# A change to a kernel

A Trainium2 kernel in raw Bass for eight cores. Each change is traced through the code before it is run; then its result is given, and at the end why.

## The inputs

From the reference program:

~~~python
D_MODEL = 1024
BATCH = 16
SEQ = 256
DEPTH = 2
DEC_BATCH = 8
DEC_SEQ = 1024
PAST_LEN = 512
GRID_W = 64
N_EVEN = (DEPTH + 1) // 2
N_ODD = DEPTH // 2
D_MIX = D_MODEL
D_FF = 4 * D_MODEL
EPS = 1e-6
GLA_HEADS = 4
GLA_DK_HEAD = (D_MODEL // 2) // GLA_HEADS
GLA_DV_HEAD = (3 * D_MODEL // 4) // GLA_HEADS
GLA_DK = GLA_HEADS * GLA_DK_HEAD
GLA_DV = GLA_HEADS * GLA_DV_HEAD
GLA_LOWRANK = 16
GLA_TAU = 16.0
GLA_CHUNK = 64
FNET_WIDTH = D_MIX - GLA_DV
FNET_GROUPS = 4
FNET_GROUP_DIM = FNET_WIDTH // FNET_GROUPS
EV_SIZES = (GLA_DK, GLA_DK, GLA_DV, GLA_DV, GLA_LOWRANK, GLA_LOWRANK, FNET_WIDTH)
EV_IN = sum(EV_SIZES)
GMLP_WIDTH = D_MIX // 2
GMLP_GROUPS = 4
GMLP_GROUP_DIM = GMLP_WIDTH // GMLP_GROUPS
GMLP_CHUNK = 128
CONV_WIDTH = D_MIX - GMLP_WIDTH
CONV_K = 3
OD_SIZES = (2 * GMLP_WIDTH, CONV_WIDTH, CONV_WIDTH, CONV_WIDTH)
OD_IN = sum(OD_SIZES)
N_MOD = 6
kernel_name = "hybrid_diffusion_gla_fnet_gmlp_shortconv_step"
def setup_inputs(seed: int = 0) -> dict:
    key = jax.random.key(seed)
    ks = iter(jax.random.split(key, 40))
    nrm = lambda shape, s: jax.random.normal(next(ks), shape, jnp.float32) * s
    D = D_MODEL
    st_shape = (DEC_BATCH, N_EVEN, GLA_HEADS, GLA_DK_HEAD, GLA_DV_HEAD)
    return {
        "x_prompt": nrm((BATCH, SEQ, D), 1.0),
        "x_sample": nrm((DEC_BATCH, DEC_SEQ, D), 1.0),
        "state_gla_fwd": nrm(st_shape, 0.5),
        "state_gla_bwd": nrm(st_shape, 0.5),
        "c": nrm((DEC_BATCH, D), 1.0),
        "c_ctx": nrm((D,), 1.0),
        "ada_w": nrm((DEPTH, D, N_MOD * D), 0.5 * D ** -0.5),
        "ada_b": nrm((DEPTH, N_MOD * D), 0.02),
        "norm_mix_g": 1.0 + nrm((DEPTH, D), 0.02),
        "norm_ffn_g": 1.0 + nrm((DEPTH, D), 0.02),
        "ffn_w1": nrm((DEPTH, D, D_FF), D ** -0.5),
        "ffn_w2": nrm((DEPTH, D_FF, D), D_FF ** -0.5),
        "ev_w_in": nrm((N_EVEN, D, EV_IN), D ** -0.5),
        "ev_w_out": nrm((N_EVEN, D_MIX, D), D_MIX ** -0.5),
        "gla_w2_f": nrm((N_EVEN, GLA_LOWRANK, GLA_DK), GLA_LOWRANK ** -0.5),
        "gla_b2_f": nrm((N_EVEN, GLA_DK), 0.5),
        "gla_w2_b": nrm((N_EVEN, GLA_LOWRANK, GLA_DK), GLA_LOWRANK ** -0.5),
        "gla_b2_b": nrm((N_EVEN, GLA_DK), 0.5),
        "gla_norm_g": 1.0 + nrm((N_EVEN, GLA_DV_HEAD), 0.02),
        "od_w_in": nrm((N_ODD, D, OD_IN), D ** -0.5),
        "od_w_out": nrm((N_ODD, D_MIX, D), D_MIX ** -0.5),
        "gmlp_ws": nrm((N_ODD, GMLP_GROUPS, GMLP_CHUNK, GMLP_CHUNK), GMLP_CHUNK ** -0.5),
        "gmlp_b": 1.0 + nrm((N_ODD, GMLP_GROUPS, GMLP_CHUNK), 0.02),
        "conv_w": nrm((N_ODD, CONV_K, CONV_WIDTH), CONV_K ** -0.5),
        "final_norm_g": 1.0 + nrm((D,), 0.02),
    }
~~~

## The kernel

This version passes the check below. Parts that the changes do not touch are left out, as marked.

~~~python
import contextlib
import numpy as np
import concourse.bass as bass
import concourse.mybir as mybir
from concourse.bass_utils import run_bass_kernel_spmd
F32 = mybir.dt.float32
BF16 = mybir.dt.bfloat16
AF = mybir.ActivationFunctionType
ALU = mybir.AluOpType
NCORES = 8
D = 1024
NSLOT = 3
# ... lines 13 to 15 left out
MO = (2, 0, 1)
# ... lines 17 to 64 left out
        self.at = {k: (i + 1) * step for i, k in enumerate(order or [])}
    def done(self, key):
        self.count += self.step
        if self.fixed:
            assert self.at[key] == self.count, (key, self.at[key], self.count)
        else:
            assert key not in self.at, key
            self.at[key] = self.count
        return self.sem, self.step
# ... lines 74 to 78 left out
    def wait_ge(self, event, key):
        value = event.at[key]
        if self.passed.get(event, 0) >= value:
            return
        if self.due:
            self.engine.wait_ge(*self.due)
        self.passed[event] = value
        self.due = (event.sem, value)
# ... lines 87 to 95 left out
def build():
# ... lines 97 to 125 left out
    with contextlib.ExitStack() as es:
        def sb(name, shape, dt=F32):
            return es.enter_context(nc.sbuf_tensor("sb_" + name, list(shape), dt))
        def event(name, order=None, step=1):
            return Event(nc, es, name, order, step)
# ... lines 131 to 252 left out
        for k, (stage, first, each) in enumerate((
                (0, 12, 1), (0, 20, 1), (1, 8, 1), (1, 16, 1), (2, 0, 2), (2, 4, 2), (2, 8, 2), (3, 0, 2), (3, 4, 2),
                (3, 8, 2), (4, 0, 1), (4, 8, 1), (4, 16, 1), (5, 0, 1))):
            for n in range(8):
                g = first + n // each
                at = (stage, g) if stage in (2, 3, 6, 7) or g < 24 else (stage + 1, g - 24)
                SUMS_AT.setdefault(at, []).append((k, n))
        SUMS = [(k, n) for k in HALVES for n in range(8)]
# ... lines 261 to 263 left out
        NG = 24
# ... lines 265 to 287 left out
        GATE_LAST = 24
# ... lines 289 to 295 left out
        EARLY = {it: FILL[2 * it:2 * it + 1] for it in range(NG)}
        LATER = {it: FILL[2 * it + 1:2 * it + 2] for it in range(NG)}
        EARLY[24], LATER[24] = DFT[0:4], DFT[4:6]
        EARLY[25], LATER[25] = [], [("tr", 8), ("tr", 9), DFT[6], ("tr", 10), ("tr", 11)]
        EARLY[26], LATER[26] = DFT[7:8], [("out", 2, 0), ("out", 2, 1)]
        EARLY[27], LATER[27] = [("out", 2, 2), ("out", 2, 3)], [("tr", 2), ("tr", 3), ("out", 2, 4)]
        EARLY[28], LATER[28] = [("tr", 4), ("tr", 5), ("out", 2, 5)], [("out", 2, 6), ("tr", 0), ("tr", 1), ("out", 2, 7)]
# ... lines 303 to 306 left out
        def norm_step(l, e):
# ... lines 308 to 314 stand in the diff
        SQ0 = [(0, m, c) for m in MO for c in range(8)]
        SQ1 = []
        for n in range(1, 5):
            if n % 2 or n == 4:
# ... lines 319 to 325 stand in the diff
        def context(n, m):
            return (n, m) == (1, MO[0])
        RING = [u for u in SQ1 if not direct(*u[:3]) and not context(*u[:2])]
        sq_at = {u: i for i, u in enumerate(RING)}
        def last_add(n, m, part=0):
            return [u for u in ADDS if u[:2] == (n, m) and u[3] == part][-1]
        def root_tile(n, m):
            return ntm[0] if (n, m) == (4, LASTB) else rstd
        def sq_tile(n, m, c, part):
            if direct(n, m, c):
                return hT[:, c - 4 if m == LASTB else 4 + MO.index(m), 0:512]
# ... lines 337 to 339 left out
        def sum_tile(n, m):
            if (n, m) == (4, LASTB):
# ... lines 342 to 355 left out
        d_ns = [[landing("d_ns%d_%d" % (k, d), range(4)) for d in range(2)] for k in range(2)]
# ... lines 357 to 363 stand in the diff
        UNITS = ([(m, unit) for m in MO[:2] for unit in range(1, 12)] + [(m, unit) for m in MO[:2] for unit in (12, 13)] +
                 [(LASTB, unit) for unit in range(1, 14)])
# ... lines 366 to 372 left out
        TR = [u[1] for it in range(NG + 5) for u in EARLY[it] + LATER[it] if u[0] == "tr"] + [6, 7]
        a_tr = event("a_tr", TR)
        a_gs, a_gl = event("a_gs", [u[1:] for u in DFT[:4]]), event("a_gl", range(2))
        PRE = [("lr", MO[1]), ("fin", MO[1], 0), ("fin", MO[1], 1)] + [("sg", 4 * MO[1] + k) for k in range(4)]
        partial = {u: slots[0][:, i * 1024:(i + 1) * 1024].bitcast(F32) for i, u in enumerate(PRE)}
        a_pre, v_sa = event("a_pre", PRE), event("v_sa", [u[1] for u in PRE if u[0] == "sg"])
        MORE = PRE[0:3]
        v_more = event("v_more", MORE)
        W1G = [(l, hf, b, m, oc) for l in range(2) for hf in range(2) for b in range(2) for m in MO for oc in range(8)]
# ... lines 382 to 403 left out
        v_gl = event("v_gl", [(c2, i) for c2 in range(2) for i in range(2)])
# ... lines 405 to 414 stand in the diff
            RES += [second_key(l, hf, *u) for hf in range(2) for u in SECOND(l, hf)]
        v_res = event("v_res", RES)
        v_nt = event("v_nt", [(n, m, c) for n in range(1, 4) for m in MO for c in range(8)])
        v_sqr = event("v_sqr", W1G)
        v_gc = event("v_gc", [(m, oc) for m in MO for oc in range(4)])
# ... lines 420 to 428 stand in the diff
        p_sx = event("p_sx", [(G, blk) for G in GS if SORD[G % 6] >= 4 for blk in range(2)])
        t_ck, t_cb, t_pre, t_more = event("t_ck"), event("t_cb"), event("t_pre"), event("t_more")
        t_st, t_ada, t_lr, t_fin, t_sg, t_xcs, t_q, t_k, t_v, t_a, t_b, t_tr, t_u, t_sc, t_o = (
            event("t_" + nm) for nm in ("st", "ada", "lr", "fin", "sg", "xcs", "q", "k", "v", "a", "b", "tr", "u", "sc", "o"))
        t_og, t_dft, t_out, t_w1, t_w2, t_gbc, t_z, t_gu, t_gv, t_gm = (
            event("t_" + nm) for nm in ("og", "dft", "out", "w1", "w2", "gbc", "z", "gu", "gv", "gm"))
        PE, ACT, DVE, POOL, SP = (Queue(e) for e in (nc.tensor, nc.scalar, nc.vector, nc.gpsimd, nc.sync))
        psum = {}
        slot_end = {}
        class Banks:
            def __init__(self, banks):
                self.banks = banks
                self.n = 0
            def take(self, key, event_, done_key):
                bank = self.banks[self.n % len(self.banks)]
                self.n += 1
                if bank in emptied:
                    PE.wait_ge(*emptied[bank])
                emptied[bank] = (event_, done_key)
                psum[key] = psf[bank]
                return psum[key]
        emptied = {}
        main, aux = Banks(range(6)), Banks((6, 7))
        quick, carry = Banks(range(4)), Banks((4, 5))
        NORM_AT = {18: ((0, 0), (0, 1), (0, 2)), 19: ((0, 3), (0, 4), (0, 5)), 20: ((0, 6), (0, 7)),
# ... lines 454 to 461 stand in the diff
            return d_x[m][c // 4], "x"
# ... lines 463 to 466 left out
        def tensor_program():
            mm = nc.tensor.matmul
            def stat0(m, c):
                if c == 0:
                    aux.take(("st", 0, m), a_ln, (0, m, 0))
                PE.wait_ge(a_sq, (0, m, c))
                i = SQ0.index((0, m, c)) % 8
                PE(mm(psum["st", 0, m][:], onesb[:], B[:, i * 512:(i + 1) * 512], start=c == 0, stop=c == 7)).then_inc(*t_st.done((0, m, c)))
            def stat(n, m, part=0):
                ps = aux.take(("st", n, m, part), a_ln, (n, m, part))
                cs = cols(n, m, 7, part)
                PE.wait_ge(p_ac, last_add(n, m, part))
                i = PE(mm(ps[:, cs], onesb[:], sum_tile(n, m)[:, cs], start=True, stop=not direct(n, m, 7)))
                for c in range(8):
                    if direct(n, m, c):
                        PE.wait_ge(a_sq, (n, m, c, part))
                        i = PE(mm(ps[:, cs], onesb[:], sq_tile(n, m, c, part)[:, cs], start=False, stop=c == 7))
                i.then_inc(*t_st.done((n, m, part)))
# ... lines 485 to 512 left out
            for i in range(4):
                ps = main.take(("cb", i), a_cb, i)
                PE(mm(ps[:], onesb[0:1, :], srow[:, i * 512:(i + 1) * 512], start=True, stop=True)).then_inc(*t_cb.done(i))
            for c in range(8):
                stat0(2, c)
# ... lines 518 to 522 left out
            for u in FIRST:
                main.take(u, *FREED[u[0]](u))
            def project(u, ps, kc, start, stop):
                if u[0] == "lr":
                    return PE(mm(ps[0:32, :], wC[:, kc, 0:32], hT[:, kc, msl(u[1])], start=start, stop=stop))
# ... lines 528 to 552 stand in the diff
                PE.wait_ge(d_ck[kc], "rows")
                PE.wait_ge(a_sc, 0)
                for b in range(2):
                    for k in range(8):
                        i = PE(mm(ps[:, b * 2:b * 2 + 2], w[:, k, b * 128:(b + 1) * 128], scT[:, k * 2:k * 2 + 2],
                                  start=k == 0, stop=k == 7))
# ... lines 559 to 566 stand in the diff
                    if kc == 7 and u[0] == "lr":
                        i.then_inc(*t_lr.done(2))
                    elif kc == 7 and u[0] == "fin":
                        i.then_inc(*t_fin.done(u[1:]))
# ... lines 571 to 577 stand in the diff
            def by_chunks():
                for u in CHUNKWISE:
                    (main if u in CHUNKWISE[:2] else aux).take(u, *FREED[u[0]](u))
                for kc in range(8):
                    PE.wait_ge(*h_done(0, LASTB, kc))
                    for u in CHUNKWISE:
                        i = project(u, psum[u], kc, kc == 0, kc == 7)
                        if kc == 7 and u[0] == "lr":
                            i.then_inc(*t_lr.done(LASTB))
# ... lines 587 to 590 left out
            for m, unit in UNITS:
# ... lines 592 to 594 left out
                if (m, unit) == (MO[1], 8):
                    for c in range(8):
                        stat0(LASTB, c)
                if m == LASTB and unit <= 4:
# ... lines 599 to 645 left out
            def out_projection(l, m, oc, banks):
# ... lines 647 to 653 left out
                for kc in range(8):
                    if l == 0:
                        rhs = hT[:, kc, msl(m)]
                        if kc < 6:
                            for j in range(4 * m, 4 * m + 4):
                                PE.wait_ge(a_tr, j)
# ... lines 660 to 677 left out
            def fill(u):
# ... lines 679 to 696 left out
                elif kind == "gs":
                    _, sq_, c2 = u
                    d256 = slots[2][:, 7168:8192].rearrange("p (j k n) -> p j k n", j=2, k=2)
                    ps = quick.take(u, a_gs, (sq_, c2))
# ... lines 701 to 707 left out
                elif kind == "gl":
                    _, c2, par = u
                    dv = slots[1][:].rearrange("p (k j t) -> p k j t", k=2, j=8)
                    ps = quick.take(u, *((v_gl, (c2, 1)) if par else (a_gl, c2)))
# ... lines 712 to 717 left out
                    i.then_inc(*t_dft.done(u))
                    slot_end["dft"] = (t_dft, u)
# ... lines 720 to 728 stand in the diff
                    i = PE(nc.tensor.transpose(pv[:, c * 128:(c + 1) * 128], sg[:, j, c * 128:(c + 1) * 128], identb))
                i.then_inc(*t_og.done(j))
            def gate_logits(G):
                h, s = head_of(G)
                ps = quick.take(("a", G), a_ea, G)
# ... lines 734 to 739 left out
            def decay_sums(G):
                h, s = head_of(G)
                ps = quick.take(("b", G), a_enb, G)
# ... lines 743 to 748 left out
            def key_transposes(G):
                h, s = head_of(G)
                ps = quick.take(("kt", G), v_kt, G)
# ... lines 752 to 780 left out
            def outputs(h, g):
                par = h % 2
                at = ats[P2.index((h, g)) % 2]
# ... lines 784 to 798 left out
            for it in range(NG + 5):
# ... lines 800 to 809 left out
                if 0 <= it - 1 < NG:
                    decay_sums(it - 1)
                if 0 <= it - 2 < NG:
# ... lines 813 to 817 left out
            def ffn(l):
                n = 1 + 2 * l
                for hf in range(2):
                    for b in range(2):
                        name = ("w1", l, hf, b)
                        w = v3(slot_of(name), 8, 1024)
                        for mi, m in enumerate(MO):
                            for oc in range(8):
                                if hf == 0 and b == 0 and mi == 0 and oc == (4 if l else 5):
                                    stat(n, MO[2])
                                ps = main.take((name, m, oc), a_relu, (l, hf, b, m, oc))
                                PE.wait_ge(*loaded(name))
                                channels(ps[:], w, oc * 128, 128, n, m).then_inc(*t_w1.done((l, hf, b, m, oc)))
                        slot_end[name] = (t_w1, (l, hf, b, m, oc))
                    for p, u in enumerate(SECOND(l, hf)):
                        b, m, part, o = u
# ... lines 834 to 840 stand in the diff
                        PE.wait_ge(*loaded(name))
                        for kc in range(16):
                            PE.wait_ge(v_sqr, (l, hf, kc // 8, m, kc % 8))
# ... lines 844 to 847 left out
            for e, (m, oc) in enumerate(EVO):
                if e < 8:
                    continue
                if e in NORM_START[0][:2]:
# ... lines 852 to 858 stand in the diff
                for oc in range(8):
                    if mi == 0 and oc == 5:
                        stat(2, MO[2])
                    ps = main.take(("gbc", m, oc), *((a_gb, (m, oc)) if oc < 4 else (v_gc, (m, oc - 4))))
# ... lines 863 to 867 left out
            for oc in range(4):
                for m in MO:
                    ps = main.take(("z", oc, m), v_z, (oc, m))
                    PE.wait_ge(*loaded("odH"))
                    channels(ps[:], wh, oc * 128, 128, 2, m).then_inc(*t_z.done((oc, m)))
                for m in MO:
                    ps = main.take(("gu", oc, m), a_u, (oc, m))
# ... lines 875 to 877 left out
            def spatial(j):
                ps = main.take(("gm", j), v_ga, j)
# ... lines 880 to 884 left out
            for k, j in enumerate(JORD):
                ps = main.take(("gv", j), a_v1, j)
# ... lines 887 to 890 left out
            for e, (m, oc) in enumerate(EVO):
                if e in (12, 20):
                    stat(3, MO[(e - 12) // 8])
                out_projection(1, m, oc, main)
# ... lines 895 to 901 stand in the diff
            def load(name):
                slot, n, src = W[name]
                at = in_slot[slot].index(name)
                if at:
                    POOL.wait_ge(*slot_end[in_slot[slot][at - 1]])
                POOL(dma(out=slots[slot][:, 0:n], in_=src)).then_inc(*d_w[slot].done(name))
            def load_half(k):
# ... lines 909 to 912 left out
                at = k % 2 * 4096
                POOL(dma(out=slots[1][:, at:at + 4096], in_=adt_d[k // 2, k % 2])).then_inc(*d_half[k % 2].done(k))
# ... lines 915 to 925 left out
            def added(n, m, c, part):
# ... lines 927 to 937 left out
                if key == last_add(n, m, part):
                    out = sum_tile(n, m)
                    at = NORMS.index((n, m, 0))
                    if NORMS[at - 2][0] and (n, m) != (4, LASTB):
                        POOL.wait_ge(t_st, NORMS[at - 2])
# ... lines 943 to 945 left out
            def add_all(n, ps):
                for u in [u for u in SQ1 if u[0] == n][ps]:
                    if u in ADDS:
                        added(*u)
# ... lines 950 to 1025 left out
            add_all(2, slice(0, 11))
            load("odH")
            add_all(2, slice(11, 22))
            load("odUV")
            add_all(2, slice(22, 24))
# ... lines 1031 to 1033 left out
            add_all(3, slice(0, 22))
            load(("w2", 1, 0, 0))
            add_all(3, slice(22, 24))
            load(("w2", 1, 0, 1))
            load(("w1", 1, 1, 0))
# ... lines 1039 to 1045 stand in the diff
                G1 = G - 1
                b1 = [i for i, (dd, _) in enumerate(blocks(s - 1)) if dd == d][0]
# ... lines 1048 to 1052 left out
        def sync_program():
            dma = nc.sync.dma_start
            SP(dma(out=pp[:], in_=pp_d)).then_inc(*d_pp.done("pp"))
            SP(dma(out=crow, in_=cr_d)).then_inc(*d_cr.done("row"))
            for i in range(2):
                SP(dma(out=xT[2][:, 4 * i:4 * i + 4, :], in_=x_d[2, :, 4 * i:4 * i + 4, :])).then_inc(*d_x[2][i].done("x"))
            SP(dma(out=cb[:, 0:CB_W2].bitcast(F32), in_=cbc_d)).then_inc(*d_cb.done("cb"))
            for i in range(2):
                SP(dma(out=xT[0][:, 4 * i:4 * i + 4, :], in_=x_d[0, :, 4 * i:4 * i + 4, :])).then_inc(*d_x[0][i].done("x"))
            for d in range(2):
                SP(dma(out=SL[d][0], in_=s0_d[d][0])).then_inc(*d_s0[d].done(0))
            def reload(m):
                for i in range(2):
                    SP(dma(out=xT[m][:, 4 * i:4 * i + 4, :], in_=x_d[m, :, 4 * i:4 * i + 4, :])).then_inc(*d_x2[m][i].done(m))
            for G in GS:
                h, s = head_of(G)
                if s == 4 and h == 2:
                    SP.wait_ge(*slot_end["evH01"])
                    SP(dma(out=slots[1][:].bitcast(F32), in_=dft_d)).then_inc(*d_dft.done("dft"))
                if s >= 4:
                    for blk, (d, g) in enumerate(blocks(s)):
                        SP.wait_ge(p_sx, (G, blk))
                        SP(dma(out=ns_d[d][s - 4, h], in_=St[s - 3][d])).then_inc(*d_ns[s - 4][d].done(h))
                if s == 3 and h < 3:
                    for blk, (d, g) in enumerate(blocks(s)):
                        SP.wait_ge(v_st, (G, 0, blk))
                        SP.wait_ge(p_sp, (G, 0, blk))
                    for d in range(2):
                        SP(dma(out=SL[d][0], in_=s0_d[d][h + 1])).then_inc(*d_s0[d].done(h + 1))
            SP.wait_ge(t_o, (2, 3))
            SP.wait_ge(p_sp, (17, 1, 1))
            reload(2)
            reload(0)
            SP.wait_ge(t_o, (3, 3))
            SP.wait_ge(p_sp, (23, 1, 1))
            reload(1)
            SP(dma(out=gbt, in_=gbs_d)).then_inc(*d_gbs.done("gbs"))
            def wait_y(m, chunks, part):
                for c in chunks:
                    if (m, c, part) in FIN:
                        SP.wait_ge(v_y, (m, c, part))
            for m in MO[:2]:
                for c in range(1, 8, 2):
                    wait_y(m, (c - 1, c), 0)
                    SP(dma(out=y_d[m, :, c - 1:c + 1, :], in_=xT[m][:, c - 1:c + 1, :])).then_inc(*d_y.done((m, c)))
            for part, cs in enumerate(PARTS):
                for c in (3, 7):
                    wait_y(LASTB, range(c - 3, c + 1), part)
                    SP(dma(out=y_d[LASTB, :, c - 3:c + 1, cs], in_=xT[LASTB][:, c - 3:c + 1, cs])).then_inc(*d_y.done((LASTB, c, part)))
# ... lines 1102 to 1108 stand in the diff
                return ACT(nc.scalar.activation(out=out, in_=in_, func=func, **kw))
            def square0(m, c):
# ... lines 1111 to 1115 left out
            def square(n, m, c, part=0):
# ... lines 1117 to 1123 left out
                elif not direct(n, m, c) and sq_at[key] >= 3:
                    n0, m0, c0, part0 = RING[sq_at[key] - 3]
                    ACT.wait_ge(p_ac, (n0, m0, c0 or 1, part0))
                out = sq_tile(*key) if direct(n, m, c) else sq_tile(*key).bitcast(F32)
                act(out[:, cs], xT[m][:, c, cs], AF.Square).then_inc(*a_sq.done(key))
            def root(n, m, part=0):
                cs = cols(n, m, 7, part)
                i = NORMS.index((n, m, part))
                ACT.wait_ge(t_st, (n, m, part if n else 7))
                if (n, m) == (1, MO[0]):
                    ACT.wait_ge(v_ke, NG - 1)
                elif i and n == 0:
                    ACT.wait_ge(v_xh, (MO[i - 1], 7))
                elif n == 4 and m == LASTB:
                    ACT.wait_ge(a_h, (3, LASTB, 7))
                elif n == 4 and m != MO[0]:
                    before = MO[MO.index(m) - 1]
                    ACT.wait_ge(v_y, (before, 7, 0))
                elif i:
                    ACT.wait_ge(v_nt, (*NORMS[i - 1][:2], 7))
                ps = psum["st", n, m, part] if n else psum["st", 0, m]
                act(lnr[:, cs], ps[:, cs], AF.Ln, bias=cst[:, 0:1]).then_inc(*a_ln.done((n, m, part)))
                ACT.wait_ge(a_ln, (n, m, part))
                act(root_tile(n, m)[:, cs], lnr[:, cs], AF.Exp, scale=-0.5).then_inc(*a_root.done((n, m, part)))
# ... lines 1148 to 1178 left out
            def keep_half(u):
                rows = slice(0, 32 if u[0] == "lr" else 128)
                ACT.wait_ge(t_ck, 3)
                ACT.wait_ge(t_pre, u)
                act(partial[u][rows, :], psum["pre", u][rows, :], AF.Copy).then_inc(*a_pre.done(u))
# ... lines 1184 to 1189 left out
            for m, unit in UNITS:
# ... lines 1191 to 1202 left out
                for c in SQ_AFTER.get((m, unit), ()):
                    ACT.wait_ge(*x_done(LASTB, c))
# ... lines 1205 to 1231 left out
            def out_transposes(j):
                ACT.wait_ge(t_og, j)
                ACT(nc.scalar.copy(out=hT[:, 0:6, tsl(j)], in_=psum["tr", j][:].bitcast(BF16)[:, 0:768].rearrange(
                    "p (c t) -> p c t", c=6))).then_inc(*a_tr.done(j))
# ... lines 1236 to 1257 left out
            def output_roots(h, g):
                c0 = h * 12 + 2 * g
                i = P2.index((h, g))
                ACT.wait_ge(t_o, (h, g))
                for jj in range(2):
# ... lines 1263 to 1266 left out
                    act(junk, psum["o", h, g][:, jj * 192:(jj + 1) * 192], AF.Square, scale=192.0 ** -0.5,
                        accum_out=ssq[:, c0 + jj:c0 + jj + 1]).then_inc(*a_ss.done(((h, g), jj)))
                ACT.wait_ge(a_ss, ((h, g), 1))
                act(lns[:, c0:c0 + 2], ssq[:, c0:c0 + 2], AF.Ln, bias=cst[:, 0:1]).then_inc(*a_l2.done((h, g)))
                ACT.wait_ge(a_l2, (h, g))
                act(rs_t[:, c0:c0 + 2], lns[:, c0:c0 + 2], AF.Exp, scale=-0.5).then_inc(*a_rs.done((h, g)))
            for it in range(NG + 5):
# ... lines 1274 to 1283 left out
                for oc in SQ_IT.get(it, ()):
                    ACT.wait_ge(v_res, ("o", 0, MO[0], oc))
                    square(1, MO[0], oc)
            def after_out(l, e):
                n = 1 + 2 * l
                if e < 24:
                    m, oc = EVO[e]
                    ACT.wait_ge(v_res, ("o", l, m, oc))
                    square(n, m, oc)
                if norm_step(l, e):
                    mi, c = norm_step(l, e)
                    if c == 0:
                        root(n, MO[mi])
                    shift(n, MO[mi], c)
            def ffn(l):
                n = 2 + 2 * l
                for hf in range(2):
                    for b in range(2):
                        for mi, m in enumerate(MO):
                            for oc in range(8):
                                e = 24 + mi * 8 + oc
                                key = (l, hf, b, m, oc)
# ... lines 1306 to 1309 left out
                                act(relu_t[i % 2][:], psum[("w1", l, hf, b), m, oc][:], AF.Relu).then_inc(*a_relu.done(key))
                                if hf == 0 and b == 0 and norm_step(l, e):
                                    after_out(l, e)
                    if hf == 0:
# ... lines 1314 to 1324 stand in the diff
                            act(xT[m][:, c, cs], xT[m][:, c, cs], AF.Copy,
                                scale=pp[:, PP_GFIN + c:PP_GFIN + c + 1]).then_inc(*a_xg.done((c, part)))
# ... lines 1327 to 1330 left out
            for e, (m, oc) in enumerate(EVO):
                if e >= 6:
                    after_out(0, e)
                for j in TR_AFTER.get((m, oc), ()):
                    out_transposes(j)
            ffn(0)
            for mi, m in enumerate(MO):
                for oc in range(8):
# ... lines 1339 to 1341 left out
                    if g == 5:
                        root(2, MO[2])
# ... lines 1344 to 1356 left out
            ACT.wait_ge(v_cv, (3, 5))
# ... lines 1358 to 1364 stand in the diff
            def stt(out, a, scalar, b, op0, op1):
# ... lines 1366 to 1368 left out
            def row_sum(k, n):
                i, oc, at = k // 2, 4 * (k % 2) + n // 2, SUMS.index((k, n))
# ... lines 1371 to 1373 left out
                if at >= 2:
                    DVE.wait_ge(v_sum, SUMS[at - 2])
                DVE(nc.vector.scalar_tensor_tensor(out=prod[at % 2][:], in0=w, scalar=1.0, in1=scb[:, n % 2, :], op0=ALU.mult,
# ... lines 1377 to 1402 left out
            def scale(n, m, c):
# ... lines 1404 to 1407 left out
                elif (n, m) == (1, MO[0]):
                    DVE.wait_ge(a_la, NG - 1)
# ... lines 1410 to 1416 left out
            def x_final(n, m, c):
                l = (n - 1) // 2
                DVE.wait_ge(v_res, ("o", l, m, c) if n % 2 else ("f", l, 1, m, c))
# ... lines 1420 to 1426 left out
            for c in range(8):
                for c0 in ((1,), (2, 3, 4, 5), (6, 7), (), (), (), (), ())[c]:
                    unit_rms(2, c0)
# ... lines 1430 to 1439 left out
                DVE(nc.vector.tensor_scalar(out=hT[:, c, msl(2)], in0=xT[2][:, c, :], scalar1=gscT[0][:, 0, c, 0:1],
                                            scalar2=modT[0][:, c, 0:1], op0=ALU.mult,
# ... lines 1442 to 1449 stand in the diff
                        tt(partial[u][rows, :], psum["more", u][rows, :], partial[u][rows, :], ALU.add).then_inc(*v_more.done(u))
            for m, unit in UNITS:
# ... lines 1452 to 1466 left out
                elif unit < 8 and m == MO[1]:
                    u = ("sg", 4 * m + unit - 4)
                    DVE.wait_ge(t_sg, ("a", u[1]))
                    DVE.wait_ge(a_pre, u)
# ... lines 1471 to 1478 left out
            def residual(key, l, b, m, oc, ps, cs=slice(0, 512)):
                stt(xT[m][:, oc, cs], ps[:, cs], modT[l][:, b * 8 + oc, CI[m]:CI[m] + 1], xT[m][:, oc, cs], ALU.mult,
                    ALU.add).then_inc(*v_res.done(key))
            def out_residual(l, m, oc):
# ... lines 1483 to 1486 left out
                else:
                    DVE.wait_ge(v_res, ("f", 0, 1, m, oc))
# ... lines 1489 to 1507 left out
            def key_copy(G):
                DVE.wait_ge(t_tr, G)
                if G >= 2:
                    DVE.wait_ge(t_u, (G - 2, 0 if SORD[(G - 2) % 6] == 3 else 1, 1))
                copy(ktk[G % 2], psum["kt", G][:].bitcast(BF16)[:, 0:512]).then_inc(*v_kt.done(G))
# ... lines 1513 to 1557 left out
            def gated(h, g):
                c0 = h * 12 + 2 * g
# ... lines 1560 to 1578 left out
            for it in range(NG + 5):
                if 0 <= it - 2 < NG - 1:
                    decayed(it - 2)
                if it == GATE_LAST + 1:
                    for h, g in P2A_AT[it]:
                        mask(h, g)
                if it < GATE_LAST:
                    for h, g in P2B_AT.get(it - 1, []):
                        gated(h, g)
                elif it == GATE_LAST + 1:
                    for h, g in P2B_AT[it]:
# ... lines 1590 to 1601 stand in the diff
                        gated(h, g)
                if it == GATE_LAST:
                    decayed(NG - 1)
# ... lines 1605 to 1615 left out
            def ffn(l):
                n = 2 + 2 * l
                for hf in range(2):
                    for b in range(2):
                        for mi, m in enumerate(MO):
                            for oc in range(8):
                                e = 24 + mi * 8 + oc
                                if hf == 0 and b == 0 and norm_step(l, e):
                                    after_out(l, e)
                                key = (l, hf, b, m, oc)
# ... lines 1626 to 1628 left out
                                if l == 0:
                                    for u in SUMS_AT.get((hf * 4 + b, mi * 8 + oc), ()):
                                        row_sum(*u)
                    for p, u in enumerate(SECOND(l, hf)):
                        b, m, part, o = u
                        key = second_key(l, hf, *u)
                        if hf and l == 0:
                            for mi_, c in NORM_AT.get(p, ()):
                                scale(n, MO[mi_], c)
                        DVE.wait_ge(t_w2, key)
                        DVE.wait_ge(v_res, ("f", l, 0, m, b * 4 + o) if hf else ("o", l, m, b * 4 + o))
                        DVE.wait_ge(v_mod, (l, 5))
                        residual(key, l, 5, m, b * 4 + o, psum[key], cols(n, m, b * 4 + o, part) if hf else slice(0, 512))
                        if l == 0:
# ... lines 1643 to 1655 stand in the diff
                tt(x, x, ntm[0][:, cs].unsqueeze(1).to_broadcast([128, c1 + 1 - c0, cs.stop - cs.start]),
                   ALU.mult).then_inc(*v_y.done((LASTB, c1, part)))
            def final(m, c, part=0):
                key = (m, c, part)
                cs = cols(4, m, 7, part)
                DVE.wait_ge(a_root, (4, m, part))
                DVE.wait_ge(v_res, ("f", 1, 1) + (key if part else (m, c)))
                stt(xT[m][:, c, cs], xT[m][:, c, cs], pp[:, PP_GFIN + c:PP_GFIN + c + 1], root_tile(4, m)[:, cs], ALU.mult,
                    ALU.mult).then_inc(*v_y.done(key))
# ... lines 1665 to 1711 left out
            for e, (m, oc) in enumerate(EVO):
                after_out(1, e)
# ... lines 1714 to 1723 stand in the diff
        vector_program()
    return nc
# ... lines 1726 to 1802 left out
~~~

## The check

Each version is built for the chip and then run in the instruction-level simulator with its race detector on. The run must end, and the outputs must be finite and agree with the reference within bounds. A version can fail by a data race, a semaphore race, a deadlock, NaN or inf, wrong values, a read of memory that it has not written, or a refusal by the build. The simulator fills memory that was never written with NaN and refuses most reads of bytes that still belong to an earlier tile.

## Change 1, to the kernel above

~~~diff
--- before.py
+++ after.py
@@ -308,7 +308,8 @@
             return next(((mi, e - e0) for mi, e0 in enumerate(NORM_START[l]) if e0 <= e < e0 + 8), None)
         JORD = [4 * m + k for m in MO for k in range(4)]
         GM_AFTER = {(2, 1): 7, (2, 3): 8, (2, 5): 9, (2, 7): 10, (0, 1): 11}
-        PARTS = (slice(0, 384), slice(384, 512))
+        PARTS = (slice(0, 256), slice(256, 384), slice(384, 512))
+        NP = len(PARTS)
         LASTB = MO[2]
         def cols(n, m, c, part):
             return PARTS[part] if (n, m) == (4, LASTB) else slice(0, 512)
@@ -319,7 +320,7 @@
                 SQ1 += [(n, m, c, 0) for m, c in EVO]
             else:
                 SQ1 += [(n, m, b * 4 + o, 0) for b in range(2) for m in MO for o in range(4)]
-        SQ1 += [(4, LASTB, c, 1) for c in range(8)]
+        SQ1 += [(4, LASTB, c, part) for part in range(1, NP) for c in range(8)]
         def direct(n, m, c):
             return n == 4 and c >= (4 if m == LASTB else 7)
         ADDS = [u for u in SQ1 if u[2] and not direct(*u[:3])]
@@ -357,7 +358,7 @@
         d_y = landing("d_y")
         a_sc, a_table = event("a_sc", [0]), event("a_table", [0])
         a_sq = event("a_sq", SQ0 + SQ1)
-        NORMS = [(n, m, 0) for n in range(5) for m in MO] + [(4, LASTB, 1)]
+        NORMS = [(n, m, 0) for n in range(5) for m in MO] + [(4, LASTB, part) for part in range(1, NP)]
         a_ln, a_root = event("a_ln", NORMS), event("a_root", NORMS)
         H_ACT = [(n, m, c) for n in range(4) for m in MO for c in range(8) if not (n == 0 and m == 2)]
         a_h = event("a_h", H_ACT)
@@ -405,10 +406,10 @@
         p_scale = event("p_scale", range(6))
         def SECOND(l, hf):
             if (l, hf) == (1, 1):
-                return [(b, m, part, o) for m in MO for part in range(2 if m == LASTB else 1) for b in range(2) for o in range(4)]
+                return [(b, m, part, o) for m in MO for part in range(NP if m == LASTB else 1) for b in range(2) for o in range(4)]
             return [(b, m, 0, o) for b in range(2) for m in MO for o in range(4)]
         def second_key(l, hf, b, m, part, o):
-            return ("f", l, hf, m, b * 4 + o) + ((1,) if part else ())
+            return ("f", l, hf, m, b * 4 + o) + ((part,) if part else ())
         RES = []
         for l in range(2):
             RES += [("o", l, m, oc) for m, oc in EVO]
@@ -420,9 +421,10 @@
         v_z = event("v_z", [(oc, m) for oc in range(4) for m in MO])
         v_cv = event("v_cv", [(oc, i) for oc in range(4) for i in range(6)])
         v_ga, v_gm = event("v_ga", JORD), event("v_gm", JORD)
-        FIN = [(m, c, 0) for m in MO[:2] for c in range(8)] + [(LASTB, c, part) for part in range(2) for c in (range(1, 8, 2), (3, 7))[part]]
+        LAST_FINALS = ((1, 3, 5, 7), (3, 7), (3, 7))
+        FIN = [(m, c, 0) for m in MO[:2] for c in range(8)] + [(LASTB, c, part) for part in range(NP) for c in LAST_FINALS[part]]
         v_y = event("v_y", FIN)
-        a_xg = event("a_xg", [(c, part) for part in range(2) for c in range(8)])
+        a_xg = event("a_xg", [(c, part) for part in range(NP) for c in range(8)])
         p_sp = event("p_sp", [(G, n, blk) for G in GS for n in range(2) for blk in range(2)
                               if not (n == 0 and SORD[G % 6] >= 4)])
         p_ac = event("p_ac", ADDS)
@@ -454,8 +456,8 @@
                    22: ((1, 0), (1, 1), (1, 2)), 23: ((1, 3), (1, 4), (1, 5))}
         LAST_AT = {10: ((0, 0), (0, 1)), 11: ((0, 2), (0, 3)), 12: ((0, 4), (0, 5)), 13: ((0, 6), (0, 7)),
                    18: ((1, 0), (1, 1)), 19: ((1, 2), (1, 3)), 20: ((1, 4), (1, 5)), 21: ((1, 6), (1, 7)),
-                   27: ((2, 1),), 28: ((2, 3),)}
-        STAT_AT = ({18: 0, 22: 1}, {9: 0, 17: 1, 26: 2})
+                   27: ((2, 0, 1),), 29: ((2, 0, 3),), 31: ((2, 0, 5),), 33: ((2, 0, 7),), 36: ((2, 1, 3),), 38: ((2, 1, 7),)}
+        STAT_AT = ({18: (0, 0), 22: (1, 0)}, {9: (0, 0), 17: (1, 0), 26: (2, 0), 34: (2, 1)})
         def h_done(n, m, c):
             return (v_h if n == 0 and m == 2 else a_h), (n, m, c)
         def x_done(m, c):
@@ -528,25 +530,29 @@
                 if u[0] == "fin":
                     return PE(mm(ps[:], wC[:, kc, 32 + u[2] * 128:160 + u[2] * 128], hT[:, kc, msl(u[1])], start=start, stop=stop))
                 return PE(mm(ps[:], hT[:, kc, tsl(u[1])], wG[:, kc, :], start=start, stop=stop))
-            def first_half(u):
-                ps = aux.take(("pre", u), a_pre, u)
-                for kc in range(4):
+            def first_half(u, chunks=range(4)):
+                if chunks[0] == 0:
+                    aux.take(("pre", u), a_pre, u)
+                for kc in chunks:
                     PE.wait_ge(*h_done(0, MO[1], kc))
-                    i = project(u, ps, kc, kc == 0, kc == 3)
-                i.then_inc(*t_pre.done(u))
+                    i = project(u, psum["pre", u], kc, kc == 0, kc == 3)
+                if chunks[-1] == 3:
+                    i.then_inc(*t_pre.done(u))
             def next_three(u):
                 ps = aux.take(("more", u), v_more, u)
                 for kc in range(4, 7):
                     PE.wait_ge(*h_done(0, MO[1], kc))
                     i = project(u, ps, kc, kc == 4, kc == 6)
                 i.then_inc(*t_more.done(u))
-            PRE_AHEAD = {4: PRE[0:1], 5: PRE[2:3], 6: PRE[4:6]}
+            PRE_AHEAD = {5: PRE[2:3], 6: PRE[4:6]}
             PRE_BEHIND = {4: PRE[1:2], 5: PRE[3:4], 6: PRE[6:7]}
             for kc in range(8):
+                if kc == 4:
+                    first_half(PRE[0], range(3, 4))
                 for u in PRE_AHEAD.get(kc, ()):
                     first_half(u)
                 if kc == 7:
-                    for u in MORE:
+                    for u in MORE[0:2]:
                         next_three(u)
                 ps = aux.take(("ck", kc), v_pm, kc)
                 w = slots[kc // 4][:, kc % 4 * 2048:(kc % 4 + 1) * 2048].rearrange("p (k n) -> p k n", k=8)
@@ -559,8 +565,15 @@
                 i.then_inc(*t_ck.done(kc))
                 if kc == 1:
                     idle_matmuls(psum["ck", kc - 1], 5)
+                if kc == 2:
+                    for c in range(4, 8):
+                        stat0(0, c)
+                if kc == 3:
+                    first_half(PRE[0], range(3))
                 for u in PRE_BEHIND.get(kc, ()):
                     first_half(u)
+                if kc == 7:
+                    next_three(MORE[2])
                 PE.wait_ge(v_h, (0, 2, kc))
                 for u in FIRST:
                     i = project(u, psum[u], kc, kc == 0, kc == 7)
@@ -571,7 +584,7 @@
                     elif kc == 7:
                         i.then_inc(*t_sg.done(("a", u[1])))
                 if kc == 1:
-                    for c in range(8):
+                    for c in range(4):
                         stat0(0, c)
             slot_end["adaP0"], slot_end["adaP1"] = (v_sa, PRE[-1][1]), (t_ck, 7)
             CHUNKWISE = [("lr", LASTB), ("fin", LASTB, 0), ("fin", LASTB, 1), ("sg", 4 * LASTB)]
@@ -720,9 +733,9 @@
                 elif kind == "out":
                     out_projection(0, u[1], u[2], quick)
                 else:
-                    out_transposes(u[1])
-            def out_transposes(j):
-                ps = quick.take(("tr", j), a_tr, j)
+                    out_transposes(u[1], quick)
+            def out_transposes(j, banks):
+                ps = banks.take(("tr", j), a_tr, j)
                 PE.wait_ge(v_og, ((3, j // 2), 1))
                 pv = ps[:].bitcast(BF16)
                 for c in range(6):
@@ -834,7 +847,7 @@
                         name = ("w2", l, hf, b)
                         w = v3(slot_of(name), 16, 512)
                         if hf == 1 and p in STAT_AT[l]:
-                            stat(n + 1, MO[STAT_AT[l][p]])
+                            stat(n + 1, MO[STAT_AT[l][p][0]], STAT_AT[l][p][1])
                         key = second_key(l, hf, *u)
                         cs = cols(n + 1, m, b * 4 + o, part) if hf else slice(0, 512)
                         ps = main.take(key, v_res, key)
@@ -852,7 +865,7 @@
                     stat(1, MO[NORM_START[0].index(e)])
                 out_projection(0, m, oc, main)
                 for j in TR_AFTER.get((m, oc), ()):
-                    out_transposes(j)
+                    out_transposes(j, aux)
             ffn(0)
             wg = v3(slot_of("odG"), 8, 1024)
             for mi, m in enumerate(MO):
@@ -895,7 +908,7 @@
                 if (m, oc) in GM_AFTER:
                     spatial(JORD[GM_AFTER[m, oc]])
             ffn(1)
-            stat(4, MO[2], 1)
+            stat(4, MO[2], NP - 1)
         tensor_program()
         def gpsimd_program():
             dma = nc.gpsimd.dma_start
@@ -1039,7 +1052,7 @@
             load(("w1", 1, 1, 1))
             load(("w2", 1, 1, 0))
             load(("w2", 1, 1, 1))
-            add_all(4, slice(0, 32))
+            add_all(4, slice(0, 16 + 8 * NP))
         def decay(G, n, blk, d):
             h, s = head_of(G)
             if n == 0:
@@ -1102,7 +1115,7 @@
             for k in range(2):
                 for d in range(2):
                     SP.wait_ge(d_ns[k][d], 3)
-            SP.wait_ge(d_y, (MO[2], 7, 1))
+            SP.wait_ge(d_y, (MO[2], 7, NP - 1))
             SP.flush()
         def scalar_program():
             def act(out, in_, func, **kw):
@@ -1314,11 +1327,11 @@
                         continue
                     for p, (_, m, c, part) in enumerate([u for u in SQ1 if u[0] == n]):
                         if p in STAT_AT[l]:
-                            root(n, MO[STAT_AT[l][p]])
+                            root(n, MO[STAT_AT[l][p][0]], STAT_AT[l][p][1])
                         if l == 0:
                             for mi_, c_ in NORM_AT.get(p, ()):
                                 shift(n, MO[mi_], c_)
-                        ACT.wait_ge(v_res, ("f", l, 1, m, c, 1) if part else ("f", l, 1, m, c))
+                        ACT.wait_ge(v_res, ("f", l, 1, m, c, part) if part else ("f", l, 1, m, c))
                         square(n, m, c, part)
                         if (n, m) == (4, LASTB):
                             cs = PARTS[part]
@@ -1358,7 +1371,7 @@
             for e in range(24):
                 after_out(1, e)
             ffn(1)
-            root(4, MO[2], 1)
+            root(4, MO[2], NP - 1)
         def vector_program():
             def tt(out, a, b, op):
                 return DVE(nc.vector.tensor_tensor(out=out, in0=a, in1=b, op=op))
@@ -1442,8 +1455,8 @@
                                             op1=ALU.add)).then_inc(*v_h.done((0, 2, c)))
                 for c0 in {2: range(4), 3: range(4, 8)}.get(c, ()):
                     unit_rms(0, c0)
-                if c == 6:
-                    for u in MORE:
+                if c >= 6:
+                    for u in MORE[0:2] if c == 6 else MORE[2:3]:
                         rows = slice(0, 32 if u[0] == "lr" else 128)
                         DVE.wait_ge(t_more, u)
                         DVE.wait_ge(a_pre, u)
@@ -1590,12 +1603,14 @@
                         gated(h, g)
                 for u in EARLY[it]:
                     fill(u)
+                if it == GATE_LAST + 1:
+                    key_copy(it - 2)
                 if 0 <= it - 3 < NG:
                     state_steps(it - 3)
                 if it != GATE_LAST + 1:
                     for h, g in P2A_AT.get(it, []):
                         mask(h, g)
-                if 0 <= it - 2 < NG:
+                if 0 <= it - 2 < NG and it != GATE_LAST + 1:
                     key_copy(it - 2)
                 if it >= GATE_LAST - 1 and it != GATE_LAST + 1:
                     for h, g in P2B_AT.get(it, []):
@@ -1643,13 +1658,14 @@
                             for s in SUMS_AT.get((hf * 4 + 2 + p // 12, p % 12), ()):
                                 row_sum(*s)
                         if hf and l:
-                            for mi_, c in LAST_AT.get(p, ()):
+                            for mi_, *at in LAST_AT.get(p, ()):
                                 if mi_ == 2:
-                                    last_block(c - 1, c, 0)
+                                    last_block(*at)
                                 else:
-                                    final(MO[mi_], c)
-            def last_block(c0, c1, part):
+                                    final(MO[mi_], *at)
+            def last_block(part, c1):
                 cs = PARTS[part]
+                c0 = c1 - (1 if part == 0 else 3)
                 DVE.wait_ge(a_root, (4, LASTB, part))
                 DVE.wait_ge(a_xg, (c1, part))
                 x = xT[LASTB][:, c0:c1 + 1, cs]
@@ -1714,10 +1730,8 @@
                 if (m, oc) in GM_AFTER:
                     spatial(JORD[GM_AFTER[m, oc]])
             ffn(1)
-            for c in (5, 7):
-                last_block(c - 1, c, 0)
-            for c in (3, 7):
-                last_block(c - 3, c, 1)
+            for c in LAST_FINALS[-1]:
+                last_block(NP - 1, c)
         gpsimd_program()
         sync_program()
         scalar_program()
~~~

### Trace

1. Hunks in order.
 - `PARTS` becomes three column slices of block LASTB (0:256, 256:384, 384:512), with `NP` = 3. `SQ1`, `NORMS`, `SECOND`, `second_key`, `FIN` and `a_xg` follow it.
 - `LAST_AT` and `STAT_AT` gain part numbers.
 - `first_half` can be split. PRE[0] runs as chunks 0..2 behind ck3 and chunk 3 before ck4 (aux banks 6, 7).
 - MORE[2] moves behind ck7.
 - `stat0(0, 4..7)` moves behind ck2.
 - `out_transposes` takes a bank pool: quick in `fill`, aux in the EVO loop.
 - `stat`, `root`, `add_all`, the SP tail wait and the ACT waits take part keys.
 - DVE splits MORE between c == 6 and c == 7, moves `key_copy(23)` earlier at it == 25, and `last_block` takes (part, c1).

2. Ordered events in the last FFN half. MO = (2, 0, 1), so LASTB = 1. `SECOND(1, 1)` gives p 0..7 for m=2, 8..15 for m=0, 16..23 for part 0, 24..31 for part 1 and 32..39 for part 2. `SQ1` for n=4 has 24 + 16 = 40 entries, and `slice(0, 16 + 8 * NP)` is 40. The ACT enumeration follows m, part, c, provided that EVO holds MO-major order as its uses imply. Then ("f",1,1,1,c,2) is the name in `second_key`, in RES and in the ACT wait alike. `a_xg` completes for parts 0, 1, 2 with c 0..7 each, which is its declared order.

3. `NORMS` and `STAT_AT`. Roots run at p = 9, 17, 26, 34 and after the loop: (4,2,0), (4,0,0), (4,1,0), (4,1,1), (4,1,2). NORMS has that order. Does the stat at 26 need something later? Part 0 ended at p=23, so `last_add(4,1,0)` and the direct squares for c 4..7 depend on residuals up to 23. Part 1 ended at 31, before 34. The final `stat(4, MO[2], NP - 1)` follows p=39. The l=0 table became tuples, and both readers index [0] and [1].

4. `v_y` order. FIN ends with part 0 at c 1, 3, 5, 7, part 1 at 3, 7 and part 2 at 3, 7. DVE calls `last_block(0, 1)`, (0,3), (0,5), (0,7) at p 27, 29, 31, 33; (1,3), (1,7) at 36, 38; (2,3), (2,7) after the loop. The order matches. `c0` gives pairs for part 0 and quads for the rest, so each covers chunks 0..7 once.

5. Can DVE block there? At p=27 it waits for `a_root (4, LASTB, 0)`. ACT issues that root before square 26, so it has waited only for residuals through 25, which DVE has done. PE issued the stat before w2 tile 26. At p=36 the root stands at 34, by the same argument. `main` needs the residual six tiles back, also done. No cycle forms.

6. Memory of the three parts. `stat` writes `ps[:, cs]`, and `root` reads the same `cs` and writes `ntm[0][:, cs]`. The new part's columns are disjoint from the earlier ones. The `ntm[0]` guard `ACT.wait_ge(a_h, (3, LASTB, 7))` stays. Each part takes a new aux bank behind the `a_ln` of its last holder, which keeps TensorE and ScalarE apart in a bank, as the Trainium skill's PSUM page requires. The direct squares use hT columns `cs`, and part 2 lies inside the old part-1 range. The ring guard names `part0`. Pool's add body is left out. The printed end uses `last_add(n, m, part)`.

7. Output DMAs. SP iterates `enumerate(PARTS)` and waits for c in FIN: for part 2, c=3 waits on (1,3,2), which covers chunks 0..3. The last wait is `(MO[2], 7, NP - 1)`, the final DMA on `d_y`. The narrowest run is 128 × 4 = 512 bytes.

8. Aux banks in the start loop, as a/b: ck0 a, ck1 b, st(0,0) a, ck2 b, ck3 a, PRE0 b, ck4 a, PRE1 b, PRE2 a, ck5 b, PRE3 a, PRE4 b, PRE5 a, ck6 b, PRE6 a, MORE0 b, MORE1 a, ck7 b, MORE2 a. Does ck2 overwrite the open statistics group? It is in the other bank. ck3 takes a behind `a_ln (0, 0, 0)`, and PE issues stat0 4..7 before it. DVE reaches `unit_rms(0, ..)` at c == 2 after `v_h(0,2,2)`, which needs ck2 only, so the later statistics do not hold it in a circle. The `start=c == 0, stop=c == 7` flags still cover one group.

9. PRE[0] split. `range(3)` has chunks[0] == 0, so it takes the bank; its last is 2, so it does not signal. `range(3, 4)` skips the take, projects kc=3 with stop and signals `t_pre`. Only the FIRST projections in main banks and a wait lie between, and the next aux take is ck4, in bank a. Can the earlier waits for `a_h(0,0,0..2)` hang? The old position waited for chunk 3 as well before ck4, and between ck3 and ck4 the FIRST projections signal nothing, as they do so only at kc == 7. The same PE signals are therefore available at the new place. `keep_half` overwrites slots[0] only after `t_ck` 3.

10. MORE split. MORE0 needs v_pm 6 and MORE1 needs `a_pre` of PRE6. ck7 needs `v_more(MORE0)`, added by DVE at c == 6 from tiles that PE issued before ck7. MORE2 needs `v_more(MORE1)`, from the same DVE step. At c == 7 DVE needs ck7 first and then MORE2, PE's order too. PE's following `v_h(0,2,7)` comes before the MORE2 add on DVE. `v_more` keeps its order, and the add precedes the UNITS loop.

11. `out_transposes(j, aux)`. All pools share the `emptied` dictionary, so bank 6 or 7 is taken behind its last reader. Could a take wait on a later `a_ln`? ACT runs `after_out(0, e)`, the root included, before `out_transposes(j)` of the same e, and PE's stat at e precedes its transposes. A later stat waits on `a_tr`, which ACT issues at an earlier e. TR ends with 6, 7, unaltered.

12. `key_copy(23)` at it = 25, now before `state_steps(22)`. It waits for `t_tr` 23 and for t_u of G = 21. `state_steps(21)` stood at it = 24. `decayed(23)` ran at it == GATE_LAST, so the transposes' source exists. Could PE need `state_steps(22)` before `key_transposes(23)`? Then DVE and PE would wait on each other. The printed PE loop shows `decay_sums(it - 1)` and then the it - 2 branch. Where the state updates stand in PE's loop, and how the carry banks are shared inside one G, is left out. No printed line makes that cycle, though none rules it out. `ktk[1]` itself stays guarded by the t_u wait.

13. Forecast. The part keys, event orders and banks agree throughout. The riskiest new access is the early `key_copy(23)`: its buffer is closed by `DVE.wait_ge(t_u, (G - 2, ...))`, and the remaining doubt is a deadlock through the unprinted PE order. The printed lines point to a pass.

Verdict before the run: it passes the check (chance of passing: 76 in 100).

### Result

The version passed the check. It also gave the right result on a Trainium2 chip.

## Why change 1 passed

A near version deadlocked:

~~~text
DeadlockException: Deadlock detected!
simulate(): machine quiescent with 24 timeline(s) still parked — deadlock:
  core 0 I-6437: parked on SemWait { wait: SyncWait { sync_type: semaphore, id: 200, ant_name: Some("p_ac"), wait_mode: sem_ge_imm, wait_value: Some(84), wait_reg: None }, receive_overhead_ns: 29 }
  core 0 I-6879: parked on SemWait { wait: SyncWait { sync_type: semaphore, id: 197, ant_name: Some("v_y"), wait_mode: sem_ge_imm, wait_value: Some(23), wait_reg: None }, receive_overhead_ns: 0 }
[cut]
~~~

From that version to this one:

~~~diff
--- before.py
+++ after.py
@@ -457,6 +457,6 @@
         LAST_AT = {10: ((0, 0), (0, 1)), 11: ((0, 2), (0, 3)), 12: ((0, 4), (0, 5)), 13: ((0, 6), (0, 7)),
                    18: ((1, 0), (1, 1)), 19: ((1, 2), (1, 3)), 20: ((1, 4), (1, 5)), 21: ((1, 6), (1, 7)),
-                   26: ((2, 0, 1),), 28: ((2, 0, 3),), 30: ((2, 0, 5),), 32: ((2, 0, 7),), 36: ((2, 1, 3),), 38: ((2, 1, 7),)}
-        STAT_AT = ({18: (0, 0), 22: (1, 0)}, {9: (0, 0), 17: (1, 0), 25: (2, 0), 34: (2, 1)})
+                   27: ((2, 0, 1),), 29: ((2, 0, 3),), 31: ((2, 0, 5),), 33: ((2, 0, 7),), 36: ((2, 1, 3),), 38: ((2, 1, 7),)}
+        STAT_AT = ({18: (0, 0), 22: (1, 0)}, {9: (0, 0), 17: (1, 0), 26: (2, 0), 34: (2, 1)})
         def h_done(n, m, c):
             return (v_h if n == 0 and m == 2 else a_h), (n, m, c)
@@ -1053,5 +1053,5 @@
             load(("w2", 1, 1, 0))
             load(("w2", 1, 1, 1))
-            add_all(4, slice(0, 32))
+            add_all(4, slice(0, 16 + 8 * NP))
         def decay(G, n, blk, d):
             h, s = head_of(G)
@@ -1116,5 +1116,5 @@
                 for d in range(2):
                     SP.wait_ge(d_ns[k][d], 3)
-            SP.wait_ge(d_y, (MO[2], 7, 1))
+            SP.wait_ge(d_y, (MO[2], 7, NP - 1))
             SP.flush()
         def scalar_program():
~~~

The riskiest place is the chain that finishes the third column slice. `SQ1` gains `for part in range(1, NP)`, and Pool must walk all of n = 4: 24 + 16 = 40 entries. The line that keeps it right is `add_all(4, slice(0, 16 + 8 * NP))`, and 16 + 24 = 40.

The near version kept `slice(0, 32)`, which stops after part 1. ADDS counts 21 for each of n = 1, 2, 3, and for n = 4 it counts 6 + 6 + 3 + 3 + 3 = 21, so 84 in all. The dropped part holds the last three (c = 1, 2, 3), and Pool ends at 81. I-6437 waits for `p_ac` at 84, which is `last_add(4, LASTB, 2)`; it is likely TensorE in the final `stat(4, MO[2], NP - 1)`.

Then `a_root` of part 2 never comes and `last_block(NP - 1, 3)` cannot run. `v_y` counts 16 + 4 + 2 = 22 before it, so I-6879, likely SP in `wait_y`, waits for 23.

The shifted `LAST_AT` and `STAT_AT` entries and SP's tail wait do not explain these values. None of them was run alone. The deciding rule comes from the code and the message: a wait for 84 needs 84 increments.

The trace in hindsight. Step 2 decided it by matching the slice to 40 entries. It did not spell out that a shorter slice starves `p_ac` at 84. Steps 3 to 5 and 7 correctly closed the chain from the statistics to the output DMA. Step 2 took the order of EVO as implied, step 6 rested on Pool's unprinted add body, and step 12 left open how TensorE orders its state updates against `key_transposes(23)`. The passing run settles that these caused no failure in the simulator. The chip run adds a right result there.

To carry over. When a block is split into one more part in a kernel with counted events, recount every producer loop with a hard-coded slice against the new list, and check that the total reaches the last value a consumer waits for.
